# A change to a kernel

A Trainium2 kernel in Tile. Each change is traced through the code before it is run; then its result is given, and at the end why.

## The inputs

From the reference program:

~~~python
D_MODEL = 1024
BATCH = 1
SEQ = 1024
DEPTH = 1
D_RNN = D_MODEL
RNN_HEADS = 8
RNN_BLOCK = D_RNN // RNN_HEADS
RNN_CONV = 4
RG_C = 8.0
ATT_HEADS = 8
HEAD_DIM = 128
ATT_WIDTH = ATT_HEADS * HEAD_DIM
Q_BLOCK = 128
D_FF = 3 * D_MODEL
FFN_CONV = 3
EPS = 1e-6
IN_SPLITS = (D_RNN, D_RNN, ATT_WIDTH, ATT_WIDTH, ATT_WIDTH, D_MODEL, D_MODEL)
D_IN = sum(IN_SPLITS)
kernel_name = "hybrid_rglru_stickbreak_adaln_convffn"
_drawn_inputs = setup_inputs
def setup_inputs(seed: int = 0) -> dict:
    key = jax.random.key(seed)
    ks = jax.random.split(key, 24)
    n = jax.random.normal
    L, D = DEPTH, D_MODEL
    u = jax.random.uniform(ks[10], (L, D_RNN), minval=0.9, maxval=0.999)
    a0 = u ** (1.0 / RG_C)
    lam = jnp.log(a0) - jnp.log1p(-a0)
    return {
        "x": n(ks[0], (BATCH, SEQ, D), jnp.float32),
        "c": n(ks[1], (BATCH, D), jnp.float32),
        "ada_w": n(ks[2], (L, D, 6 * D), jnp.float32) * (0.5 * D ** -0.5),
        "ada_b": n(ks[3], (L, 6 * D), jnp.float32) * 0.01,
        "norm1_g": 1.0 + 0.05 * n(ks[4], (L, D), jnp.float32),
        "w_in": n(ks[5], (L, D, D_IN), jnp.float32) * D ** -0.5,
        "conv_w": n(ks[6], (L, RNN_CONV, D_RNN), jnp.float32) * RNN_CONV ** -0.5,
        "conv_b": n(ks[7], (L, D_RNN), jnp.float32) * 0.01,
        "rg_wa": n(ks[8], (L, RNN_HEADS, RNN_BLOCK, RNN_BLOCK), jnp.float32) * RNN_BLOCK ** -0.5,
        "rg_ba": n(ks[9], (L, D_RNN), jnp.float32) * 0.01,
        "rg_wx": n(ks[11], (L, RNN_HEADS, RNN_BLOCK, RNN_BLOCK), jnp.float32) * RNN_BLOCK ** -0.5,
        "rg_bx": n(ks[12], (L, D_RNN), jnp.float32) * 0.01,
        "rg_lambda": lam.astype(jnp.float32),
        "q_norm_g": 1.0 + 0.05 * n(ks[13], (L, HEAD_DIM), jnp.float32),
        "k_norm_g": 1.0 + 0.05 * n(ks[14], (L, HEAD_DIM), jnp.float32),
        "w_out": n(ks[15], (L, D, D), jnp.float32) * D ** -0.5,
        "norm2_g": 1.0 + 0.05 * n(ks[16], (L, D), jnp.float32),
        "ffn_up": n(ks[17], (L, D, 2 * D_FF), jnp.float32) * D ** -0.5,
        "ffn_conv_w": n(ks[18], (L, FFN_CONV, 2 * D_FF), jnp.float32) * FFN_CONV ** -0.5,
        "ffn_conv_b": n(ks[19], (L, 2 * D_FF), jnp.float32) * 0.01,
        "ffn_down": n(ks[20], (L, D_FF, D), jnp.float32) * D_FF ** -0.5,
    }
def setup_inputs(seed=0):
    import zlib
    import numpy as np
    out = dict(_drawn_inputs(seed))
    spreads = {}
    factors = {'ada_b': 2.856,
     'conv_b': 5.451,
     'rg_ba': 64.0,
     'rg_bx': 25.317,
     'q_norm_g': 8.0,
     'k_norm_g': 8.0,
     'ffn_conv_b': 8.0}
    for name, (base, spread) in spreads.items():
        noise = np.random.default_rng([zlib.crc32(name.encode()), seed]).standard_normal(out[name].shape)
        drawn = base * np.exp(spread * noise) if base else spread * noise
        out[name] = __import__('jax').numpy.asarray(drawn.astype(out[name].dtype))
    for name, factor in factors.items():
        out[name] = (out[name] * factor).astype(out[name].dtype)
    return out
~~~

## The kernel

This version passes the check below. Parts that the changes do not touch are left out, as marked.

~~~python
import math
from contextlib import ExitStack
import concourse.bass as bass
import concourse.tile as tile
from concourse import mybir
from concourse._compat import with_exitstack
from concourse.masks import make_identity
F32 = mybir.dt.float32
F32R = mybir.dt.float32r
I32 = mybir.dt.int32
BF16 = mybir.dt.bfloat16
AF = mybir.ActivationFunctionType
ALU = mybir.AluOpType
P = 128
S = 1024
D = 1024
NB = D // P
H2 = 512
HEADS = 8
DFF = 3072
NF = DFF // P
GRP = 6
EPS = 1e-6
RG_C = 8.0
COLS = [("g1", 8), ("cb", 8), ("ba", 8), ("bx", 8), ("lam", 8), ("g2", 8), ("gq", 1), ("gk", 1), ("cw", 32),
        ("ab", 48), ("fb", 48), ("fw", 144)]
BUFS = {"raw": 2, "wh": 4, "wl": 4, "pre": 4, "beta": 3, "sg": 4}
WHOLE = (5, 7)
AHEAD = 2000
@with_exitstack
def trunk(ctx, tc, x, x_t, c, cols, ada_t, w_in, rg_w, w_out, ffn_up, ffn_down, out):
    nc = tc.nc
    out = out[0]
    mm = nc.tensor.matmul
    act = nc.scalar.activation
    tt = nc.vector.tensor_tensor
    stt = nc.vector.scalar_tensor_tensor
    tsc = nc.vector.tensor_scalar
    cst = ctx.enter_context(tc.tile_pool(name="cst", bufs=1))
    A = ctx.enter_context(tc.tile_pool(name="A", bufs=32))
    B = ctx.enter_context(tc.tile_pool(name="B", bufs=8))
    wstack = ExitStack()
    W = wstack.enter_context(tc.tile_pool(name="W", bufs=2))
    def atile(name):
        return A.tile([P, H2], F32R, tag="a", name=name)
    def btile(name):
        return B.tile([P, S], F32, tag="b", name=name)
    def lo_of(out_, full, hi_):
        return tt(out=out_, in0=full, in1=hi_.bitcast(F32), op=ALU.subtract)
    ident = cst.tile([P, P], F32, name="ident")
    make_identity(nc, ident)
    sel = W.tile([P, 4, P], F32, tag="raw", name="sel").rearrange("p k m -> p (k m)")[:, :256].rearrange("p (a b) -> p a b", a=16)
    nc.gpsimd.memset(sel, 0.0)
    nc.gpsimd.affine_select(out=sel, in_=sel, compare_op=ALU.not_equal, fill=1.0, base=0,
                            pattern=[[1, 16], [-1, 16]], channel_multiplier=0)
    selr = cst.tile([P, 16, 16], F32R, name="selr")
    nc.vector.tensor_copy(selr, sel)
    par = cst.tile([P, sum(k for _, k in COLS)], F32, name="par")
    nc.sync.dma_start(par, cols)
    mod = cst.tile([P, 48], F32, name="mod")
    first, n0 = {}, 0
    for name, k in COLS:
        first[name] = n0
        n0 += k
    def col(name, j=0, k=1):
        return par[:, first[name] + j:first[name] + j + k]
    one = ExitStack()
    pp = one.enter_context(tc.tile_pool(name="m1p", bufs=1, space=bass.MemoryType.PSUM))
    cb = one.enter_context(tc.tile_pool(name="cb", bufs=1)).tile([P, D], F32, name="cb")
    gqs = cst.tile([P, 1], F32, name="gqs")
    def rsqrt(pool, src, p, n, scale, name):
        m = pool.tile([P, n], F32, tag="rs_m", name=name + "m", bufs=1)[:p]
        y = pool.tile([P, n], I32, tag="rs_y", name=name + "y", bufs=1)[:p]
        r = pool.tile([P, n], F32, tag="rs_r", name=name + "r", bufs=1)[:p]
        t = pool.tile([P, n], F32, tag="rs_t", name=name + "t", bufs=1)[:p]
# ... lines 76 to 79 left out
        for _ in range(3):
# ... lines 81 to 87 left out
    s1 = cst.tile([P, NB], F32, name="s1")
    s2 = cst.tile([P, NB], F32, name="s2")
    sp8 = cst.tile([P, NB], F32, name="sp8")
    nsp8 = cst.tile([P, NB], F32, name="nsp8")
    m1 = one.enter_context(tc.tile_pool(name="m1", bufs=1))
    def wsplit(w, j, n, name, ahead=AHEAD, lo_eng=None):
        kk = 4 // n
        parts = []
        with tc.high_priority(offset=ahead):
            for i in range(NB // kk):
                raw = W.tile([P, kk, n * P], F32, tag="raw", name=f"{name}r{i}", bufs=2)
                for b in range(n):
                    nc.sync.dma_start(raw[:, :, b * P:(b + 1) * P], w[j + b, :, kk * i:kk * i + kk, :])
                wh = W.tile([P, kk, n * P], F32R, tag="wh", name=f"{name}h{i}", bufs=4)
                wl = W.tile([P, kk, n * P], F32R, tag="wl", name=f"{name}l{i}", bufs=4)
                nc.scalar.copy(wh, raw)
                (lo_eng or nc.vector).tensor_tensor(out=wl, in0=raw, in1=wh.bitcast(F32), op=ALU.subtract)
                parts.append((wh, wl))
        return parts
    def dot(t, n):
        stt(out=t, in0=t, scalar=1.0, in1=cb, op0=ALU.mult, op1=ALU.mult, accum_out=mod[:, n:n + 1])
    def modulate(t, n):
        dot(t, n)
        tt(out=mod[:, n:n + 1], in0=mod[:, n:n + 1], in1=col("ab", n), op=ALU.add)
    def halves(t, hf):
        return t[:, hf * H2:(hf + 1) * H2]
    def gemm(acc, parts, hi, lo, hfs, ks=range(NB)):
        for k in ks:
            wh, wl = parts[k // 4]
            for i, (w, r) in enumerate(((wh, hi), (wh, lo), (wl, hi))):
                for hf in hfs:
                    mm(acc[hf], w[:, k % 4], r[k][hf], start=(k == 0 and i == 0), stop=(k == NB - 1 and i == 2))
    ab1 = cst.tile([P, NB], F32, name="ab1")
    nc.vector.tensor_scalar_add(ab1, col("ab", 8, 8), 1.0)
    ada_rows = ada_t.rearrange("(n p) k -> n p k", p=P)
    def load_modulation(j):
        if j == 0:
            both = m1.tile([P, 2, D], F32, tag="vh", name="ada0")
            sh, sc = both[:, 0], both[:, 1]
            nc.sync.dma_start(sc, ada_rows[8])
            nc.sync.dma_start(sh, ada_rows[0])
        elif j % 3 < 2:
            both = m1.tile([P, 2, D], F32, tag=("vh", "vl")[j % 3], name=f"ada{j}")
            nc.sync.dma_start(both, ada_t.rearrange("(n p) k -> p n k", p=P)[:, j:j + 9:8, :])
            sh, sc = both[:, 0], both[:, 1]
        else:
            sh = m1.tile([P, D], F32, tag="ah", name=f"ada{j}", bufs=2)
            sc = m1.tile([P, D], F32, tag="al", name=f"ada{8 + j}", bufs=2)
            nc.sync.dma_start(sc, ada_rows[8 + j])
            nc.sync.dma_start(sh, ada_rows[j])
        return sc, sh
    def scale_shift(j, sc, sh):
        if j:
            dot(sc, 8 + j)
        dot(sh, j)
        stt(out=s1[:, j:j + 1], in0=mod[:, 8 + j:9 + j], scalar=ab1[:, j:j + 1], in1=col("g1", j),
            op0=ALU.add, op1=ALU.mult)
        return tt(out=mod[:, j:j + 1], in0=mod[:, j:j + 1], in1=col("ab", j), op=ALU.add)
    def first_split(comp, rtag, htag, ltag, eng):
        parts = []
        for i in range(2):
            raw = (W if rtag == "raw" else m1).tile([P, 4, P], F32, tag=rtag, name=f"w{comp}_0r{i}", bufs=BUFS[rtag])
            nc.sync.dma_start(raw, w_in[comp * NB, :, 4 * i:4 * i + 4, :])
            wh = (W if htag == "wh" else m1).tile([P, 4, P], F32R, tag=htag, name=f"w{comp}_0h{i}", bufs=BUFS[htag])
            wl = (W if ltag == "wl" else m1).tile([P, 4, P], F32R, tag=ltag, name=f"w{comp}_0l{i}", bufs=BUFS[ltag])
            nc.scalar.copy(wh, raw)
            eng.tensor_tensor(out=wl, in0=raw, in1=wh.bitcast(F32), op=ALU.subtract)
            parts.append((wh, wl))
        return parts
    R2 = 32 + NB
    tmp = m1.tile([P, H2], F32, tag="prr", name="sel2f", bufs=4)[:, :NB * R2].rearrange("p (a b) -> p a b", a=NB)
    nc.gpsimd.memset(tmp, 0.0)
    for d in (0, 32):
        nc.gpsimd.affine_select(out=tmp, in_=tmp, compare_op=ALU.not_equal, fill=1.0, base=d,
                                pattern=[[1, NB], [-1, R2]], channel_multiplier=0)
    sel2 = m1.tile([P, H2], F32R, tag="prr", name="sel2", bufs=4)[:, :NB * R2].rearrange("p (a b) -> p a b", a=NB)
    nc.vector.tensor_copy(sel2, tmp)
    er = m1.tile([P, NB, P], F32R, tag="ada", name="er")[:R2]
# ... lines 166 to 168 left out
    eps = cst.tile([P, 1], F32, name="eps")
    nc.gpsimd.memset(eps, EPS)
    xnT = [btile(f"xnT{j}") for j in range(NB)]
    for j in range(NB):
        nc.sync.dma_start(xnT[j], x_t[j * P:(j + 1) * P, :])
    nc.sync.dma_start(cb, c.broadcast_to((P, D)))
    ada0 = load_modulation(0)
    first_w = {3: first_split(3, "raw", "wh", "wl", nc.gpsimd)}
    first_w[2] = first_split(2, "pre", "wh", "wl", nc.gpsimd)
    ada1 = load_modulation(1)
    first_w[6] = first_split(6, "pre", "beta", "sg", nc.gpsimd)
    st = pp.tile([P, H2], F32, tag="st", name="stx")[:R2, :P]
    with tc.high_priority(offset=AHEAD):
        for j in range(NB):
            sq = m1.tile([P, S], F32, tag="y", name=f"sq{j}", bufs=2)
# ... lines 184 to 187 left out
            else:
                sh = m1.tile([P, S], F32R, tag="ah", name=f"sh{j}", bufs=2)
                sl_ = m1.tile([P, S], F32R, tag="al", name=f"sl{j}", bufs=2)
                act(sh, xnT[j], AF.Square)
                if j in (1, 3, 6):
                    act(sq, xnT[j], AF.Square)
                else:
                    eng = nc.gpsimd if j % 2 == 0 else nc.vector
                    eng.tensor_tensor(out=sq, in0=xnT[j], in1=xnT[j], op=ALU.mult)
                lo_of(sl_, sq, sh)
# ... lines 198 to 203 left out
        def small(tag, dt=F32):
            return m1.tile([P, P], dt, tag=tag, name=f"x{tag}")[:R2]
# ... lines 206 to 212 left out
        tt(out=t_, in0=t_, in1=m, op=ALU.mult)
# ... lines 214 to 216 left out
        rbs = m1.tile([P, S], F32, tag="y", name="rbs", bufs=2)
        rb = [pp.tile([P, H2], F32, tag=tag, name=f"rb{tag}") for tag in ("st", "py")]
# ... lines 219 to 224 left out
    first_acc = {comp: [pp.tile([P, H2], F32, tag=tag, name=f"acc{comp}_0_{hf}", bufs=2) for hf in range(2)]
                 for comp, tag in ((3, "acc"), (2, "z"), (6, "tp"))}
    for j in range(NB):
        loaded = ada0 if j == 0 else ada1 if j == 1 else load_modulation(j)
        with ExitStack() as queued:
            for ins in (split_done,) if j == 0 else (after, done) if j == 1 else (los[j - 2], done):
                queued.enter_context(tc.issue_after(ins.ins))
            done = scale_shift(j, *loaded)
        with tc.high_priority(offset=AHEAD):
            if j > 0:
                nc.gpsimd.tensor_tensor(out=xnT[j], in0=xnT[j], in1=rbs, op=ALU.mult)
            for hf in range(2):
                sl = halves(xnT[j], hf)
                hi[j][hf] = atile(f"hh{j}_{hf}")
                lo[j][hf] = atile(f"hl{j}_{hf}")
                for dst in (hi[j][hf], sl):
                    act(dst, sl, AF.Identity, bias=mod[:, j:j + 1], scale=s1[:, j:j + 1])
# ... lines 242 to 247 left out
    tu = cst.tile([P, NB], F32, name="tu")
    ts_ = cst.tile([P, NB], F32, name="ts_")
    tz = cst.tile([P, NB], F32, name="tz")
# ... lines 251 to 254 left out
    tt(out=ts_, in0=ts_, in1=tu, op=ALU.mult)
    tt(out=tz, in0=ts_, in1=ts_, op=ALU.mult)
    nc.vector.memset(tu, 1.0 / 17)
    for m in (15, 13, 11, 9, 7, 5, 3, 1):
        tt(out=tu, in0=tu, in1=tz, op=ALU.mult)
        nc.vector.tensor_scalar_add(tu, tu, 1.0 / m)
    tt(out=tu, in0=tu, in1=ts_, op=ALU.mult)
# ... lines 262 to 267 left out
    dram = ctx.enter_context(tc.tile_pool(name="dr", bufs=1, space=bass.MemoryType.DRAM))
    ybd = dram.tile([HEADS, P, S], F32, name="ybd")
    gts = dram.tile([2, D], F32, name="gts")
    rkd = dram.tile([HEADS, S], F32, name="rkd")
    x2d = dram.tile([NB, P, D], F32, name="x2d")
    h2d = dram.tile([NB, P, H2], F32, name="h2d")
    td = dram.tile([NF, P, S], F32, name="td")
    def proj(comp, h, evac):
        parts = wsplit(w_in, comp * NB + h, 1, f"w{comp}_{h}") if h or comp not in first_acc else None
        for hf in range(2):
            if parts:
                acc = pp.tile([P, H2], F32, tag="acc", name=f"acc{comp}_{h}_{hf}", bufs=2)
                gemm({hf: acc}, parts, hi, lo, (hf,))
            else:
                acc = first_acc[comp][hf]
            with tc.high_priority(offset=AHEAD):
                evac(hf, acc)
    def pre(name):
        return m1.tile([P, H2], F32, tag="pre", name=name, bufs=4)
    def prr(name):
        return m1.tile([P, H2], F32R, tag="prr", name=name, bufs=4)
    def squares(st, base, hf, acc, nm):
        sh, sq, sl_ = prr(f"sh{nm}"), pre(f"sq{nm}"), prr(f"sl{nm}")
        act(sh, acc, AF.Square)
        act(sq, acc, AF.Square)
        lo_of(sl_, sq, sh)
        for s_ in (sh, sl_):
            for t in range(4):
                row = base + 4 * hf + t
                mm(st, selr[:, row], s_[:, t * P:(t + 1) * P], start=(row == 0 and s_ is sh),
                   stop=(row == 15 and s_ is sl_))
    def qk(h):
        st = pp.tile([P, H2], F32, tag="st", name=f"st{h}", bufs=1)[:16, :P]
        kg = [None, None]
        def evac_k(hf, acc):
            kg[hf] = pre(f"kg{h}_{hf}")
            act(kg[hf], acc, AF.Identity, scale=col("gk"))
            squares(st, 0, hf, acc, f"k{h}_{hf}")
        qh = B.tile([P, S], F32R, tag="b", name=f"qh{h}")
        ql = B.tile([P, S], F32R, tag="b", name=f"ql{h}")
        def evac_q(hf, acc):
            act(halves(qh, hf), acc, AF.Identity, scale=gqs)
            stt(out=halves(ql, hf), in0=acc, scalar=gqs, in1=halves(qh, hf).bitcast(F32),
                op0=ALU.mult, op1=ALU.subtract)
            squares(st, 8, hf, acc, f"q{h}_{hf}")
        proj(3, h, evac_k)
        proj(2, h, evac_q)
        with tc.high_priority(offset=AHEAD):
            r16 = rsqrt(m1, st, 16, P, 1.0 / P, f"r{h}")
            ptr = pp.tile([P, H2], F32, tag="st", name=f"rt{h}", bufs=1)[:, :16]
            nc.tensor.transpose(ptr, r16, ident[:16, :16])
            rkq = m1.tile([P, 24], F32, tag="rkq", name=f"rkq{h}", bufs=2)
            nc.vector.tensor_copy(rkq[:, 0:16], ptr)
            nc.vector.tensor_scalar_mul(rkq[:, 16:24], ptr[:, 8:16], -1.0)
            nc.sync.dma_start(rkd[h].rearrange("(t p) -> t p", p=P), r16[:NB])
            kh = B.tile([P, S], F32R, tag="b", name=f"kh{h}")
            kl = B.tile([P, S], F32R, tag="b", name=f"kl{h}")
            for hf in range(2):
                rb = m1.tile([P, H2], F32, tag="prr", name=f"rb{h}_{hf}", bufs=4)
                nc.sync.dma_start(rb, halves(rkd[h:h + 1], hf).broadcast_to((P, H2)))
                tt(out=kg[hf], in0=rb, in1=kg[hf], op=ALU.mult)
                nc.scalar.copy(halves(kh, hf), kg[hf])
                lo_of(halves(kl, hf), kg[hf], halves(kh, hf))
        return qh, ql, kh, kl, rkq
    def values(h):
        parts = wsplit(w_in, 4 * NB + h, 2, f"wv{h}")
        vh = m1.tile([P, NB, 2 * P], F32R, tag="vh", name=f"vh{h}")
        vl = m1.tile([P, NB, 2 * P], F32R, tag="vl", name=f"vl{h}")
        for tq in range(4):
            hf = tq // 2
            acc = pp.tile([P, H2], F32, tag="acc", name=f"accv{h}_{tq}", bufs=2)
            for k in range(NB):
                wh, wl = parts[k // 2]
                for t in range(2):
                    ts_ = slice((tq % 2 * 2 + t) * P, (tq % 2 * 2 + t + 1) * P)
                    for i, (r, w) in enumerate(((hi, wh), (hi, wl), (lo, wh))):
                        mm(acc[:, t * 2 * P:(t + 1) * 2 * P], r[k][hf][:, ts_], w[:, k % 2],
                           start=(k == 0 and i == 0 and t == 0),
# ... lines 346 to 352 left out
    def attention(h, y, qh, ql, kh, kl, rkq, vt):
        vh, vl = vt
        d0 = (h % 2) * P
        for g in range(NB // 2):
            nslab = (2 * g + 5) // 4
            ah = [m1.tile([P, 4, 2, P], F32R, tag="ah", name=f"ah{h}_{g}_{i}", bufs=2) for i in range(nslab)]
            al = [m1.tile([P, 4, 2, P], F32R, tag="al", name=f"al{h}_{g}_{i}", bufs=2) for i in range(nslab)]
            for e in range(2):
# ... lines 361 to 364 left out
                for i in range((qb + 4) // 4 - 1, -1, -1):
# ... lines 366 to 368 left out
                    z = pp.tile([P, H2], F32, tag="z", name=f"z{h}_{qb}_{i}", bufs=2)
# ... lines 370 to 372 left out
                    beta = m1.tile([P, H2], F32, tag="beta", name=f"beta{h}_{qb}_{i}", bufs=3)
                    st = m1.tile([P, H2 + 1], F32, tag="st", name=f"stk{h}_{qb}_{i}", bufs=3)
                    act(st[:, :n], z[:, :n], AF.Sigmoid, scale=rkq[:, 16 + qb:17 + qb])
                    act(beta[:, :n], z[:, :n], AF.Sigmoid, scale=rkq[:, 8 + qb:9 + qb])
                    if last:
                        for part, fill in ((st[:, n - P:n], 1.0), (beta[:, n - P:n], 0.0)):
                            nc.gpsimd.affine_select(out=part, in_=part, compare_op=ALU.is_gt, fill=fill, base=0,
                                                    pattern=[[-1, P]], channel_multiplier=1)
                    if last:
                        nc.gpsimd.memset(st[:, n:n + 1], 1.0)
                    else:
                        nc.gpsimd.tensor_copy(st[:, n:n + 1], right)
                    rev = st[:, 0:n][:, ::-1]
                    nc.vector.tensor_tensor_scan(out=rev, data0=rev, data1=rev,
                                                 initial=1.0 if last else right,
                                                 op0=ALU.mult, op1=ALU.bypass)
                    right = st[:, 0:1]
                    last_tt = tt(out=beta[:, :n], in0=beta[:, :n], in1=st[:, 1:n + 1], op=ALU.mult)
                    nk = n // P
                    tp = pp.tile([P, H2], F32, tag="tp", name=f"tp{h}_{qb}_{i}", bufs=2)
# ... lines 393 to 397 left out
            ada = m1.tile([P, D], F32, tag="ada", name=f"ada{h}_{g}")
            nc.sync.dma_start(ada, ada_rows[16 + 4 * h + g])
            with tc.issue_after(last_tt.ins):
                modulate(ada, 16 + 4 * h + g)
            py = pp.tile([P, H2], F32, tag="py", name=f"py{h}_{g}", bufs=1)
            nkb = 2 * g + 2
            for kb in range(nkb):
                e0 = 1 if kb == 2 * g + 1 else 0
                for i, (vv, aa) in enumerate(((vh, ah), (vh, al), (vl, ah))):
                    mm(py[:, e0 * P:2 * P], vv[:, kb, d0:d0 + P], aa[kb // 4][:, kb % 4, e0:2],
                       start=(kb == 0 and i == 0), stop=(kb == nkb - 1 and i == 2))
            nc.scalar.copy(y[:, 2 * g * P:(2 * g + 2) * P], py[:, :2 * P])
    def gate_b(h):
        sg = []
        def evac_g(hf, acc):
            g = m1.tile([P, H2], F32, tag="sg", name=f"sg{h}_{hf}", bufs=4)
            act(g, acc, AF.Sigmoid)
            sg.append(g)
        proj(6, h, evac_g)
        return sg
    def gate_row(i):
        n = (16, 40)[i]
        ptr = pp.tile([P, H2], F32, tag="st", name=f"gt{i}p", bufs=1)[:NB, :P]
        nc.tensor.transpose(ptr, mod[:, n:n + 8], ident)
        row = m1.tile([P, P], F32, tag="rs_m", name=f"gt{i}r")[:NB]
        nc.vector.tensor_copy(row, ptr)
        nc.sync.dma_start(gts[i].rearrange("(t p) -> t p", p=P), row)
    for h in range(HEADS):
        y = m1.tile([P, S], F32, tag="y", name=f"yb{h}", bufs=2)
        qkh = qk(h)
        if h % 2 == 0:
            sg = gate_b(h)
            vt = values(h)
            attention(h, y, *qkh, vt)
        else:
            attention(h, y, *qkh, vt)
            if h in (3, 7):
                gate_row(h // 7)
            sg = gate_b(h)
        for hf in range(2):
            tt(out=halves(y, hf), in0=halves(y, hf), in1=sg[hf], op=ALU.mult)
        nc.sync.dma_start(ybd[h], y)
    early_ga = []
    for h in range(4):
        early_ga.append(btile(f"ga{h}"))
        proj(5, h, lambda hf, acc: act(halves(early_ga[-1], hf), acc, AF.Sigmoid))
    stt(out=s2, in0=mod[:, 32:40], scalar=1.0, in1=col("g2", 0, 8), op0=ALU.add, op1=ALU.mult)
    one.close()
    banks = ExitStack()
    fps = banks.enter_context(tc.tile_pool(name="fps", bufs=2, space=bass.MemoryType.PSUM))
    def acc_tile(name):
        return fps.tile([P, S], F32, tag="acc", name=name, bufs=3)
    m3 = ctx.enter_context(tc.tile_pool(name="m3", bufs=2, side="right"))
    wo = [[None, None] for _ in range(NB)]
    with ExitStack() as both:
        wo1 = both.enter_context(tc.tile_pool(name="wo1", bufs=1))
        def wo_rows(k, tags=None):
            h_, l_ = [], []
            for hf in range(2):
                raw = W.tile([P, H2], F32, tag="raw", name=f"wor{k}_{hf}", bufs=2)
                nc.sync.dma_start(raw, w_out[k * P:(k + 1) * P, hf * H2:(hf + 1) * H2])
                for lst, nm in ((h_, "h"), (l_, "l")):
                    if tags:
                        tag, n = tags[len(h_) + len(l_)]
                        lst.append(m2.tile([P, H2], F32R, tag=tag, name=f"wo{nm}{k}_{hf}", bufs=n))
                    else:
                        lst.append(wo1.tile([P, H2], F32R, tag=f"wo{nm}{k}_{hf}", name=f"wo{nm}{k}_{hf}"))
                nc.scalar.copy(h_[hf], raw)
                lo_of(l_[hf], raw, h_[hf])
            wo[k] = (h_, l_)
        m2 = both.enter_context(tc.tile_pool(name="m2", bufs=2))
        def proj2(comp, h):
            parts = wsplit(w_in, comp * NB + h, 1, f"w{comp}_{h}")
            acc = acc_tile(f"acc{comp}_{h}")
            gemm([halves(acc, 0), halves(acc, 1)], parts, hi, lo, (0, 1))
            return acc
        def t2(tag, h, hf, dt=F32, bufs=2):
            return m2.tile([P, H2], dt, tag=tag, name=f"{tag}{h}_{hf}", bufs=bufs)
        order = [None]
        def act_next(*args, **kw):
            with tc.issue_after(order[0]) if order[0] is not None else ExitStack():
                order[0] = act(*args, **kw).ins
        def lru_head(h):
            acc = proj2(0, h)
            raw = m2.tile([P, 2, P], F32, tag="rg", name=f"rg{h}")
            nc.sync.dma_start(raw, rg_w[h])
            gh = m2.tile([P, 2, P], F32R, tag="rgh", name=f"rgh{h}")
            gl = m2.tile([P, 2, P], F32R, tag="rgl", name=f"rgl{h}")
            nc.scalar.copy(gh, raw)
            lo_of(gl, raw, gh)
            xcs = []
            with tc.high_priority(offset=AHEAD):
# ... lines 490 to 499 left out
            for hf in range(2):
                xh, xl = t2("xh", h, hf, F32R, 1), t2("xl", h, hf, F32R, 1)
                nc.gpsimd.tensor_scalar(out=xh, in0=xcs[hf], scalar1=1.0, scalar2=None, op0=ALU.mult)
                lo_of(xl, xcs[hf], xh)
                for i, (b, nm, lst) in enumerate((("ba", "r", rs), ("bx", "i", is_))):
                    pg = fps.tile([P, H2], F32, tag="px", name=f"pg{h}_{hf}_{b}", bufs=2)
# ... lines 506 to 518 left out
        def lru_tail(h, rs, is_, ths):
# ... lines 520 to 526 left out
            for hf in range(2):
# ... lines 528 to 530 left out
                nc.vector.tensor_tensor_scan(out=y, data0=as_[hf], data1=is_[hf],
                                             initial=0.0 if hf == 0 else hs[0][:, H2 - 1:H2],
                                             op0=ALU.mult, op1=ALU.add)
                hs.append(y)
            return hs
        def gate(comp, h, func):
            acc = proj2(comp, h)
            gs = []
            for hf in range(2):
                gs.append(t2(f"gate{comp}", h, hf))
                with tc.high_priority(offset=AHEAD):
                    act_next(gs[hf], halves(acc, hf), func)
            return gs
        gt1 = wo1.tile([P, D], F32, name="gt1", bufs=1)
        nc.sync.dma_start(gt1, gts[0:1].broadcast_to((P, D)))
        for h in range(HEADS):
            mix.append(btile(f"mix{h}"))
            nc.sync.dma_start(mix[h], ybd[h])
            head = lru_head(h)
            gelu = gate(1, h, AF.Gelu_apprx_tanh)
            hs = lru_tail(h, *head)
            ga = gate(5, h, AF.Sigmoid) if h >= len(early_ga) else [halves(early_ga[h], hf) for hf in range(2)]
            for g in (gelu, ga):
                for hf in range(2):
# ... lines 555 to 561 left out
        for hf in range(2):
            for k in range(NB):
                mh[k][hf] = atile(f"mh{k}_{hf}")
                ml[k][hf] = atile(f"ml{k}_{hf}")
                nc.scalar.copy(mh[k][hf], halves(mix[k], hf))
                lo_of(ml[k][hf], halves(mix[k], hf), mh[k][hf])
# ... lines 568 to 571 left out
        er4 = m3.tile([4, 4, P], F32R, name="er4", bufs=1)
        nc.vector.tensor_copy(er4, ident[:4, :4].unsqueeze(2).to_broadcast([4, 4, P]))
        x2 = []
        def out_block(t):
            hf, ts_ = t // 4, slice((t % 4) * P, (t % 4 + 1) * P)
            xt = btile(f"x2_{t}")
            nc.sync.dma_start(xt, x[t * P:(t + 1) * P, :])
            acc = acc_tile(f"ao{t}")
            for k in range(NB):
                wh, wl = wo[k]
                for i, (m, w) in enumerate(((mh, wh), (mh, wl), (ml, wh))):
                    for nf in range(2):
                        mm(halves(acc, nf), m[k][hf][:, ts_], w[nf],
                           start=(k == 0 and i == 0), stop=(k == NB - 1 and i == 2))
            for nf in range(2):
                og = m2.tile([P, H2], F32, tag="hs", name=f"og{t}_{nf}")
                tt(out=og, in0=halves(acc, nf), in1=halves(gt1, nf), op=ALU.mult)
                tt(out=halves(xt, nf), in0=og, in1=halves(xt, nf), op=ALU.add)
            x2.append(xt)
            nc.sync.dma_start(x2d[t], xt)
            junk = m2.tile([P, D], BF16, tag="hs", name=f"junk2_{t}")
            ss = m3.tile([P, 1], F32, tag="ss", name=f"ss2_{t}")
            act(junk, xt, AF.Square, accum_out=ss)
            r2 = rsqrt(m3, ss, P, 1, 1.0 / D, f"r2_{t}")
            nc.vector.tensor_copy(r4[hf][:, t % 4:t % 4 + 1], r2)
        r4 = [m3.tile([P, 4], F32, tag="r4", name=f"r4_{hf}") for hf in range(2)]
        def norm_rows(hf):
            pr = fps.tile([P, H2], F32, tag="px", name=f"pr{hf}", bufs=2)[:4, :P]
            nc.tensor.transpose(pr, r4[hf], ident)
            rh = m3.tile([4, P], F32R, tag="rh", name=f"rh{hf}", bufs=1)
            rl = m3.tile([4, P], F32R, tag="rl", name=f"rl{hf}", bufs=1)
            nc.vector.tensor_copy(rh, pr)
            lo_of(rl, pr, rh)
            pb = fps.tile([P, H2], F32, tag="px", name=f"pb{hf}", bufs=2)
            for u in range(4):
                mm(pb[:, u * P:(u + 1) * P], er4[:, u], rh, start=True, stop=False)
                mm(pb[:, u * P:(u + 1) * P], er4[:, u], rl, start=False, stop=True)
            rb2 = m3.tile([P, H2], F32, tag="rb2", name=f"rb2_{hf}", bufs=1)
            nc.scalar.copy(rb2, pb)
            return rb2
        def normed(hf, j, rb2, dst, rounded=None):
            px = fps.tile([P, H2], F32, tag="px", name=f"px2{hf}_{j}", bufs=2)
            for u in range(4):
                nc.tensor.transpose(px[:, u * P:(u + 1) * P], x2[4 * hf + u][:, j * P:(j + 1) * P], ident)
            tt(out=dst, in0=px, in1=rb2, op=ALU.mult)
            sc, sh = s2[:, j:j + 1], mod[:, 24 + j:25 + j]
            if rounded is not None:
                act(rounded, dst, AF.Identity, bias=sh, scale=sc)
            if rounded is None or j % 2 == 0:
                act(dst, dst, AF.Identity, bias=sh, scale=sc)
            else:
                tsc(out=dst, in0=dst, scalar1=sc, scalar2=sh, op0=ALU.mult, op1=ALU.add)
        Bm = {n: ([None] * 4, [None] * 4) for n in range(1, 8)}
        for t in range(4):
            out_block(t)
        rb2 = norm_rows(0)
        for n, j0 in ((1, 0), (2, 4)):
            for i in range(4):
                h_, l_ = atile(f"b{n}h{i}"), atile(f"b{n}l{i}")
                hn = m3.tile([P, H2], F32, tag="hn", name=f"hn0_{j0 + i}")
                normed(0, j0 + i, rb2, hn, h_)
                lo_of(l_, hn, h_)
                nc.sync.dma_start(h2d[j0 + i], hn)
                Bm[n][0][i], Bm[n][1][i] = h_, l_
        for t in range(4, NB):
            out_block(t)
    wstack.close()
    banks.close()
    H = ctx.enter_context(tc.tile_pool(name="H", bufs=24, reuse_waits="tile"))
    F = ctx.enter_context(tc.tile_pool(name="F", bufs=1, reuse_waits="tile"))
    fps = banks.enter_context(tc.tile_pool(name="ups", bufs=2, space=bass.MemoryType.PSUM, reuse_waits="tile"))
    def bank_tile(name):
        return fps.tile([P, H2], F32, tag="q", name=name, bufs=6)
    def htile(name, dt=F32R):
        return H.tile([P, H2], dt, tag="h", name=name)
    def raw_tile(name):
        return F.tile([P, H2], F32, tag="raw", name=name, bufs=11)
    def split(full, h_, l_, eng=None):
        nc.scalar.copy(h_, full)
        (eng or nc.vector).tensor_tensor(out=l_, in0=full, in1=h_.bitcast(F32), op=ALU.subtract)
    EARLY = 4
    ORDER = (1, 6, 5, 2, 7, 3, 4)
    raws, fulls, ups, ys, cs = {}, {}, {}, {}, {}
    def quarter(j, half, name):
        t = raw_tile(name)
        nc.sync.dma_start(t.rearrange("p (k m) -> p k m", k=4), ffn_up[j, :, 4 * half:4 * half + 4, :])
        return t
    def parts_of(f, n, eng=None):
        h_ = F.tile([P, H2], F32R, tag="wh", name=f"uh{f}_{n}", bufs=9)
        l_ = F.tile([P, H2], F32R, tag="wl", name=f"ul{f}_{n}", bufs=9)
        split(fulls[f][n], h_, l_, eng)
        ups[f, n] = h_, l_
    def products_of(f):
        return ORDER if f >= EARLY else tuple(n for n in ORDER if n > 2)
    def load(f):
        if f < NF:
            raws[f] = [quarter(j, half, f"a{i}{half}_{f}") for i, j in ((2, NF + f), (1, f)) for half in range(2)]
    def sums(f, step):
        if f >= NF:
            return
        sub = nc.gpsimd.tensor_tensor
        a21, a22, a11, a12 = raws[f]
        full = fulls.setdefault(f, {1: a11, 2: a12, 4: a22})
        if step == 0:
            full[5] = raw_tile(f"s1_{f}")
            sub(out=full[5], in0=a21, in1=a22, op=ALU.add)
        elif step == 1:
            full[6] = raw_tile(f"s2_{f}")
            sub(out=full[6], in0=full[5], in1=a11, op=ALU.subtract)
        elif step == 2:
            full[7] = a21
            sub(out=a21, in0=a11, in1=a21, op=ALU.subtract)
        else:
            full[3] = raw_tile(f"s4_{f}")
            sub(out=full[3], in0=a12, in1=full[6], op=ALU.subtract)
    def splits(f):
        if f >= NF:
            return []
        return [(lambda n=n: parts_of(f, n, nc.gpsimd if n in (2, 3, 4) else nc.vector)) for n in products_of(f)]
    def product(bank, w, n, first, last):
        for k in range(4):
            ks = slice(k * P, (k + 1) * P)
            for i, (a, b) in enumerate(((0, 0), (0, 1), (1, 0))):
                mm(bank, w[a][:, ks], Bm[n][b][k], start=(first and k == 0 and i == 0),
                   stop=(last and k == 3 and i == 2), skip_group_check=True)
    def early(f, bank):
        ys[f] = btile(f"yg{f}")
        with tc.high_priority(offset=AHEAD):
            fulls[f] = {n: quarter(f, n - 1, f"e{n}_{f}") for n in (1, 2)}
            for n in (1, 2):
                parts_of(f, n)
            del fulls[f]
        product(bank, ups[f, 1], 1, True, False)
        with tc.high_priority(offset=AHEAD):
            nc.scalar.copy(halves(ys[f], 1), bank)
        product(bank, ups[f, 2], 2, False, True)
        with tc.high_priority(offset=AHEAD):
            nc.scalar.copy(halves(ys[f], 0), bank)
    def conv_steps(f):
        if f < 0:
            return [lambda: None] * 7
        def taps(i, d):
            j, y = ((f, ys[f][0]), (NF + f, ys[f][1]))[i]
            if d == 0:
                cs[f, i] = btile(f"c{j}")
                act(cs[f, i], y, AF.Identity, bias=col("fb", j), scale=col("fw", 2 * 48 + j))
            else:
                stt(out=cs[f, i][:, d:], in0=y[:, :S - d], scalar=col("fw", (2 - d) * 48 + j), in1=cs[f, i][:, d:],
                    op0=ALU.mult, op1=ALU.add)
        def step0():
            taps(0, 0)
            taps(0, 1)
            taps(1, 0)
        def step4():
            taps(1, 2)
            act(cs[f, 0], cs[f, 0], AF.Gelu_apprx_tanh)
        def step5():
            tt(out=cs[f, 0], in0=cs[f, 0], in1=cs[f, 1], op=ALU.mult)
            nc.sync.dma_start(td[f], cs[f, 0])
        return [step0, lambda: taps(0, 2), lambda: None, lambda: taps(1, 1), step4, step5, lambda: None]
    def up(f):
        which = products_of(f)
        bank = {}
        if f >= EARLY:
            ys[f] = btile(f"yg{f}"), btile(f"yv{f}")
            bank[1] = bank[2] = bank_tile(f"au{f}_1")
        else:
            ys[f] = ys[f], btile(f"yv{f}")
        yg, yv = ys[f]
# ... lines 741 to 743 left out
        for slot, n in enumerate(ORDER):
            for a, b in ((6, 6), (5, 3), (7, 4)):
                if n == a:
                    bank[a] = bank[b] = bank_tile(f"au{f}_{a}")
            if n in which:
                product(bank[n], ups.pop((f, n)), n, n in (1, 6, 5, 7), n in (2, 6, 3, 4))
            if slot == 0:
                load(f + 2)
                sums(f + 1, 3)
            conv_[slot]()
            upto = -(-len(todo) * (slot + 1) // 7)
            for s_ in todo[done:upto]:
                s_()
            done = upto
            if slot in (3, 4, 5):
                sums(f + 2, slot - 3)
            if n == 1 and n in which:
                nc.scalar.copy(p1, bank[1])
            elif n == 2 and n in which:
                nc.scalar.copy(halves(yg, 0), bank[1])
            elif n == 6:
                tt(out=u, in0=bank[6], in1=p1, op=ALU.add)
            elif n == 5:
                tt(out=v, in0=bank[5], in1=u, op=ALU.add)
            elif n == 7:
                tt(out=v, in0=bank[7], in1=v, op=ALU.add)
            elif n == 3:
                tt(out=p1, in0=bank[5], in1=u, op=ALU.add)
            elif n == 4:
                tt(out=u, in0=bank[7], in1=u, op=ALU.add)
    rb2 = norm_rows(1)
    for f in range(EARLY):
        early(f, bank_tile(f"ae{f}"))
    with tc.high_priority(offset=AHEAD):
        back, second = {}, {}
        for i in range(4):
            for j in (i, 4 + i):
                second[j] = htile(f"n1_{j}", F32)
                normed(1, j, rb2, second[j])
        for i in range(4):
            for j in (i, 4 + i):
                back[j] = raw_tile(f"n0_{j}")
                nc.sync.dma_start(back[j], h2d[j])
            b11, b21, b12, b22 = back[i], back[4 + i], second[i], second[4 + i]
            def keep(n, full, tile_):
                Bm[n][0][i], Bm[n][1][i] = tile_(f"b{n}h{i}"), tile_(f"b{n}l{i}")
                split(full, Bm[n][0][i], Bm[n][1][i])
            t2_ = m3.tile([P, H2], F32, tag="hn", name=f"t2_{i}")
            tt(out=b11, in0=b12, in1=b11, op=ALU.subtract)
            tt(out=t2_, in0=b22, in1=b11, op=ALU.subtract)
            keep(6, t2_, atile)
            keep(5, b11, atile)
            nc.gpsimd.tensor_tensor(out=b12, in0=b22, in1=b12, op=ALU.subtract)
            nc.gpsimd.tensor_tensor(out=b21, in0=b21, in1=t2_, op=ALU.subtract)
            keep(7, b12, htile)
            keep(3, b22, htile)
            keep(4, b21, htile)
    with tc.high_priority(offset=AHEAD):
        load(0)
        load(1)
        for step in range(4):
            sums(0, step)
        for do in splits(0):
            do()
        for step in range(3):
            sums(1, step)
    with tc.manual_schedule():
        for f in range(NF):
            up(f)
        for do in conv_steps(NF - 1):
            do()
    banks.close()
    fps = ctx.enter_context(tc.tile_pool(name="dps", bufs=2, space=bass.MemoryType.PSUM, reuse_waits="tile"))
    gt2 = F.tile([P, D], F32, name="gt2", bufs=1)
    nc.sync.dma_start(gt2, gts[1:2].broadcast_to((P, D)))
    for t in range(NB):
        x2[t] = btile(f"x3_{t}")
        nc.sync.dma_start(x2[t], x2d[t])
    def down_parts(f):
        def two(kind):
            place = f % 9
            if place < 4:
                return atile(f"{kind}h{f}"), atile(f"{kind}l{f}")
            if place < 7:
                return htile(f"{kind}h{f}"), htile(f"{kind}l{f}")
            return tuple(F.tile([P, H2], F32R, tag=tag, name=f"{kind}{tag}{f}", bufs=9) for tag in ("wh", "wl"))
        ts, ds = [], []
        with tc.high_priority(offset=AHEAD):
            for hf in range(2):
                raw = raw_tile(f"tr{f}_{hf}")
                nc.sync.dma_start(raw, td[f][:, hf * H2:(hf + 1) * H2])
                ts.append(two(f"t{hf}"))
                split(raw, *ts[-1])
                raw = raw_tile(f"dr{f}_{hf}")
                nc.sync.dma_start(raw, ffn_down[f * P:(f + 1) * P, hf * H2:(hf + 1) * H2])
                nc.gpsimd.tensor_tensor(out=raw, in0=raw, in1=halves(gt2, hf), op=ALU.mult)
                ds.append(two(f"d{hf}"))
                split(raw, *ds[-1])
        return ts, ds
    def down(group, last):
        for t in range(NB):
            hf, ts_ = t // 4, slice((t % 4) * P, (t % 4 + 1) * P)
            if last and t >= NB - 2:
                parts = [(0,), (1,)]
                acc = [fps.tile([P, H2], F32, tag="px", name=f"ad{t}_{nf}", bufs=2) if t == NB - 1 else
                       halves(acc_tile(f"ad{t}_{nf}"), 0) for nf in range(2)]
            else:
                full = acc_tile(f"ad{t}_{group[0]}")
                acc, parts = [halves(full, 0), halves(full, 1)], [(0, 1)]
            for nfs in parts:
                for fi, f in enumerate(group):
                    ts, ds = dparts[f]
                    for i, (a, w) in enumerate(((0, 0), (0, 1), (1, 0))):
                        for nf in nfs:
                            mm(acc[nf], ts[hf][a][:, ts_], ds[nf][w], start=(fi == 0 and i == 0),
                               stop=(fi == len(group) - 1 and i == 2))
                cs = slice(nfs[0] * H2, (nfs[-1] + 1) * H2)
                with tc.high_priority(offset=AHEAD):
                    tt(out=x2[t][:, cs], in0=full if len(nfs) == 2 else acc[nfs[0]], in1=x2[t][:, cs], op=ALU.add)
                if last:
                    nc.sync.dma_start(out[t * P:(t + 1) * P, cs], x2[t][:, cs])
    dparts = {}
    for g0 in range(0, NF, GRP):
# ... lines 867 to 872 left out
    def blocks(w):
        return w.reshape(NB, P, -1, P).transpose(2, 1, 0, 3)
# ... lines 875 to 891 left out
def kernel(**inputs):
# ... lines 893 to 896 left out
    for name, a in lay_out(inputs).items():
        arrays[f"in_{name}_dram"] = a
        args.append(nc.dram_tensor(f"in_{name}_dram", a.shape, mybir.dt.from_np(a.dtype), kind="ExternalInput").ap())
    args.append(nc.dram_tensor("out_0_dram", (1, S, D), F32, kind="ExternalOutput").ap())
# ... lines 901 to 905 left out
~~~

## The check

Each version is built for the chip and then run in the instruction-level simulator with its race detector on. The run must end, and the outputs must be finite and agree with the reference within bounds. A version can fail by a data race, a semaphore race, a deadlock, NaN or inf, wrong values, a read of memory that it has not written, or a refusal by the build. The simulator fills memory that was never written with NaN and refuses most reads of bytes that still belong to an earlier tile. Tile gives a tile its slot at its first write; tiles of one tag take their slots in the order in which the code first writes them, while other ready work may be reordered; a deadlock over slots is found when the kernel is built. The race detector takes semaphore waits and drains, with what follows from them, as order. Queue order serves between TensorE's matmuls and transposes, except in the row-tile case below; on another engine it does not order a compute instruction's write after an earlier compute instruction's read, whatever the distance. It also counts as data races, when nothing orders them, two engines on one PSUM bank and 32-partition quadrant, reads included; two matmuls from different row tiles of one tiling mode into one bank and quadrant; and two Pool instructions in which different Q7 cores both read or both write the same 16 partitions, the cores being counted from each operand's start partition. A wait on an engine's compute instruction covers its earlier compute instructions. Most reads of SBUF or PSUM bytes last written under another tensor's name are refused, padding included.

## Change 1, to the kernel above

~~~diff
--- before.py
+++ after.py
@@ -39,8 +39,7 @@
     cst = ctx.enter_context(tc.tile_pool(name="cst", bufs=1))
     A = ctx.enter_context(tc.tile_pool(name="A", bufs=32))
     B = ctx.enter_context(tc.tile_pool(name="B", bufs=8))
-    wstack = ExitStack()
-    W = wstack.enter_context(tc.tile_pool(name="W", bufs=2))
+    W = ctx.enter_context(tc.tile_pool(name="W", bufs=2))
     def atile(name):
         return A.tile([P, H2], F32R, tag="a", name=name)
     def btile(name):
@@ -635,7 +634,6 @@
                 Bm[n][0][i], Bm[n][1][i] = h_, l_
         for t in range(4, NB):
             out_block(t)
-    wstack.close()
     banks.close()
     H = ctx.enter_context(tc.tile_pool(name="H", bufs=24, reuse_waits="tile"))
     F = ctx.enter_context(tc.tile_pool(name="F", bufs=1, reuse_waits="tile"))
@@ -644,21 +642,30 @@
         return fps.tile([P, H2], F32, tag="q", name=name, bufs=6)
     def htile(name, dt=F32R):
         return H.tile([P, H2], dt, tag="h", name=name)
+    BOTH = {"wh": (4, 5), "wl": (4, 5)}
+    taken = dict.fromkeys(BOTH, 0)
+    def f_tile(tag, name, dt=F32R):
+        in_w, in_f = BOTH[tag]
+        n, taken[tag] = taken[tag] % (in_w + in_f), taken[tag] + 1
+        if n < in_w:
+            return W.tile([P, H2], dt, tag=tag, name=name, bufs=in_w)
+        return F.tile([P, H2], dt, tag=tag, name=name, bufs=in_f)
     def raw_tile(name):
-        return F.tile([P, H2], F32, tag="raw", name=name, bufs=11)
+        return F.tile([P, H2], F32, tag="raw", name=name, bufs=10)
     def split(full, h_, l_, eng=None):
         nc.scalar.copy(h_, full)
         (eng or nc.vector).tensor_tensor(out=l_, in0=full, in1=h_.bitcast(F32), op=ALU.subtract)
     EARLY = 4
     ORDER = (1, 6, 5, 2, 7, 3, 4)
     raws, fulls, ups, ys, cs = {}, {}, {}, {}, {}
-    def quarter(j, half, name):
-        t = raw_tile(name)
+    def w_raw(name):
+        return W.tile([P, H2], F32, tag="raw", name=name, bufs=2)
+    def quarter(j, half, name, tile_=raw_tile):
+        t = tile_(name)
         nc.sync.dma_start(t.rearrange("p (k m) -> p k m", k=4), ffn_up[j, :, 4 * half:4 * half + 4, :])
         return t
     def parts_of(f, n, eng=None):
-        h_ = F.tile([P, H2], F32R, tag="wh", name=f"uh{f}_{n}", bufs=9)
-        l_ = F.tile([P, H2], F32R, tag="wl", name=f"ul{f}_{n}", bufs=9)
+        h_, l_ = f_tile("wh", f"uh{f}_{n}"), f_tile("wl", f"ul{f}_{n}")
         split(fulls[f][n], h_, l_, eng)
         ups[f, n] = h_, l_
     def products_of(f):
@@ -697,9 +704,9 @@
     def early(f, bank):
         ys[f] = btile(f"yg{f}")
         with tc.high_priority(offset=AHEAD):
-            fulls[f] = {n: quarter(f, n - 1, f"e{n}_{f}") for n in (1, 2)}
+            fulls[f] = {n: quarter(f, n - 1, f"e{n}_{f}", w_raw if f == 0 else raw_tile) for n in (1, 2)}
             for n in (1, 2):
-                parts_of(f, n)
+                parts_of(f, n, nc.gpsimd)
             del fulls[f]
         product(bank, ups[f, 1], 1, True, False)
         with tc.high_priority(offset=AHEAD):
@@ -775,29 +782,27 @@
     for f in range(EARLY):
         early(f, bank_tile(f"ae{f}"))
     with tc.high_priority(offset=AHEAD):
-        back, second = {}, {}
+        b11, b12, b22 = ([htile(f"n{n}_{i}", F32) for i in range(4)] for n in (11, 12, 22))
+        b21 = [raw_tile(f"n21_{i}") for i in range(4)]
+        def keep(n, i, full, tile_):
+            Bm[n][0][i], Bm[n][1][i] = tile_(f"b{n}h{i}"), tile_(f"b{n}l{i}")
+            split(full, Bm[n][0][i], Bm[n][1][i])
         for i in range(4):
-            for j in (i, 4 + i):
-                second[j] = htile(f"n1_{j}", F32)
-                normed(1, j, rb2, second[j])
+            nc.sync.dma_start(b11[i], h2d[i])
+            nc.sync.dma_start(b21[i], h2d[4 + i])
         for i in range(4):
-            for j in (i, 4 + i):
-                back[j] = raw_tile(f"n0_{j}")
-                nc.sync.dma_start(back[j], h2d[j])
-            b11, b21, b12, b22 = back[i], back[4 + i], second[i], second[4 + i]
-            def keep(n, full, tile_):
-                Bm[n][0][i], Bm[n][1][i] = tile_(f"b{n}h{i}"), tile_(f"b{n}l{i}")
-                split(full, Bm[n][0][i], Bm[n][1][i])
+            normed(1, i, rb2, b12[i])
+            normed(1, 4 + i, rb2, b22[i])
+        for i in range(4):
             t2_ = m3.tile([P, H2], F32, tag="hn", name=f"t2_{i}")
-            tt(out=b11, in0=b12, in1=b11, op=ALU.subtract)
-            tt(out=t2_, in0=b22, in1=b11, op=ALU.subtract)
-            keep(6, t2_, atile)
-            keep(5, b11, atile)
-            nc.gpsimd.tensor_tensor(out=b12, in0=b22, in1=b12, op=ALU.subtract)
-            nc.gpsimd.tensor_tensor(out=b21, in0=b21, in1=t2_, op=ALU.subtract)
-            keep(7, b12, htile)
-            keep(3, b22, htile)
-            keep(4, b21, htile)
+            tt(out=b11[i], in0=b12[i], in1=b11[i], op=ALU.subtract)
+            tt(out=t2_, in0=b22[i], in1=b11[i], op=ALU.subtract)
+            keep(6, i, t2_, atile)
+            nc.gpsimd.tensor_tensor(out=b21[i], in0=b21[i], in1=t2_, op=ALU.subtract)
+            nc.gpsimd.tensor_tensor(out=b12[i], in0=b22[i], in1=b12[i], op=ALU.subtract)
+        for n, full, tile_ in ((5, b11, atile), (7, b12, htile), (3, b22, htile), (4, b21, htile)):
+            for i in range(4):
+                keep(n, i, full[i], tile_)
     with tc.high_priority(offset=AHEAD):
         load(0)
         load(1)
@@ -826,7 +831,7 @@
                 return atile(f"{kind}h{f}"), atile(f"{kind}l{f}")
             if place < 7:
                 return htile(f"{kind}h{f}"), htile(f"{kind}l{f}")
-            return tuple(F.tile([P, H2], F32R, tag=tag, name=f"{kind}{tag}{f}", bufs=9) for tag in ("wh", "wl"))
+            return tuple(f_tile(tag, f"{kind}{tag}{f}") for tag in ("wh", "wl"))
         ts, ds = [], []
         with tc.high_priority(offset=AHEAD):
             for hf in range(2):
~~~

### Trace

1. Hunks in order.
- W moves from `wstack` to `ctx` and is never closed early. Tags: raw 2, wh 4, wl 4.
- `wstack.close()` goes.
- `f_tile` sends tags wh and wl through a cycle of nine: four in W, five in F.
- F's raw tag goes from `bufs=11` to `bufs=10`. `w_raw` uses W's two raw slots.
- `early`: f == 0 loads into `w_raw`; the low parts are subtracted on `nc.gpsimd`.
- The second-half block: b11 becomes an H tile as b12 and b22 already were, b21 stays in F raw, and `keep` is regrouped by n.
- `down_parts` takes wh and wl from `f_tile`.

2. Does W staying open overflow SBUF? Bytes per partition:
- A 32*2048 = 65536, B 8*4096 = 32768, H 24*2048 = 49152, W 10*2048 = 20480.
- F 20*2048 + 4096 (gt2) = 45056. Sum 212992.
- Printed cst tiles come to about 3360: ident 512, selr 1024, par 322 columns padded to 1312, mod 192, the rest small.
- m3 is about 9472: er4 2048, hn 4096, rb2 2048, rh and rl 1024, small ones 256.

The total is 225824, against 223776 before. The Trainium skill gives 224 KiB active, 229376 bytes, and about 208 KiB after descriptor scratch. The earlier total already exceeds the latter, so that reserve is evidently not fully taken here. Growth is 2048 bytes, with 3552 left under 229376. No refusal follows from this.

3. Are the new operands legal? `parts_of(f, n, nc.gpsimd)` subtracts SBUF from SBUF into SBUF, with no PSUM operand. The wh, wl and raw tiles in W are [P, 512] of 4-byte elements, the same bytes as the former [P, kk, n*P]. `t.rearrange("p (k m) -> p k m", k=4)` is valid on a `w_raw` tile. Legal.

4. Does the second-half arithmetic keep its values? For each i: b11 = b12 - b11, t2_ = b22 - b11, b21 = b21 - t2_, b12 = b22 - b12. The order of dependent reads matches the old code: t2_ reads the new b11, and b12 is overwritten after b11 has used it. b22 is unchanged when `keep(3, ...)` splits it. The bytes of b11 and b21 come from h2d, stored by `nc.sync.dma_start(h2d[j0 + i], hn)`; b12 and b22 come from `normed`. Each is written under its own name before its first read. The values agree.

5. H slots: 12 full tiles, then keep(7) 8, keep(3) 8, keep(4) 8, in 24 slots. After keep(7), 20 are taken; b11 (after keep 5) and b12 (after keep 7) return 8. keep(3) takes 8 of the 12 free. b22 then returns 4, leaving 8 for keep(4). It ends at exactly 24. In a ring, keep(3) reuses the b11 slots and keep(4) those of b12 and b22, all finished by then. A: 16 tiles for n = 1, 2 plus 16 for n = 6, 5 make 32; mh and ml are released by `out_block`. This closes.

6. wh/wl cycle in `up`: f holds seven, consumed in ORDER, and splits of f+1 are written in ORDER. Product `slot` precedes split `slot`, so live tiles stay near seven of nine, and the oldest goes first. In each sub-pool the reuse follows the same order. The eight early tiles end at their products. `down_parts`: f = 7, 8 use eight, f = 16 needs the group before it finished, as with nine slots in one pool. The driver lines are partly left out, and the capacity is unchanged.

7. F raw at the start: early f = 1..3 take six, b21 four, total ten. load(0) takes the early slots after the splits. load(1) may wait for b21, released by keep(4), which needs no raw slot. `sums(0, 3)` would be the eleventh tile after 4 + 4 + 2. For f = 0 `products_of` excludes 1 and 2, so variable `a11` ends at step 2 and gives its slot. No cycle.

8. F raw inside `tc.manual_schedule()`. At slot 0 of up(f): `load(f + 2)` then `sums(f + 1, 3)`, then one split from `todo`. The line that forms `todo` is left out; the call `splits(0)` before the loop implies that it holds the splits of f+1.
- up(0): f+1 = 1 is early. Its a11 is dead after step 2, leaving a21, a22, a12, s1, s2 (5). load(2) adds 4, making 9; s4_1 is the tenth. Fits.
- up(3): f+1 = 4 is not early. `ORDER` includes 1 and 2, so a11_4 and a12_4 must still be split. Live: a21, a22, a11, a12, s1, s2 (6). load(5) adds 4, making 10. `full[3] = raw_tile(f"s4_{f}")` is the eleventh.
- up(12): the same, 6 + 4 + 1 = 11.
- up(22): load(24) does nothing, so 7.

The old `bufs=11` was exactly this peak. The new ten are one short from up(3) on.

9. Can a slot appear for s4_4? All readers that free a tile are splits of f = 4, and the first, n = 1 on a11_4, is written after `sums(f + 1, 3)`. Splits of f = 3 all fell in up(2), so nothing older remains. If instructions are placed in code order, the Pool subtract writing s4_4 needs a slot whose release stands behind it in the order: a cycle the build finds. If only each engine's order is kept, the ACT copy and DVE subtract for a11_4 could run while Pool waits, and it would resolve. The block is named manual, and code order is what it plausibly fixes. W's two idle raw slots are not offered: `quarter` in `load` defaults to `raw_tile`.

10. Races: Tile orders all reuse across W and F, and h2d reads follow its writes. The regrouped block adds no PSUM access.

11. Weighing: space, H slots, arithmetic and the wh/wl cycle close. The raw tag is left needing eleven slots with ten in the fixed-order loop, first at up(3). The forecast is a slot deadlock at build, with doubt about whether the manual block lets other engines run ahead.

Verdict before the run: it deadlocks (chance of passing: 40 in 100).

### Result

The version passed the check.

## Why change 1 passed

A near version deadlocked:

~~~text
DeadlockException: Deadlock detected!
Tile s2_4_10253 (needed by I-10254, InstTensorTensor from kernel.py::685) is waiting for a slot of tag 'raw' of pool 'W' (bufs=2); all of that tag's slots are held by a21_3_10062, s1_4_10232.
If the tiles on a line above must be live at the same time, raise bufs= for their tag or give some of them another tag.
  line 904, in kernel: with tile.TileContext(nc, schedule_with_timeline_sim=True) as tc:
~~~

From that version to this one:

~~~diff
--- before.py
+++ after.py
@@ -643,5 +643,5 @@
     def htile(name, dt=F32R):
         return H.tile([P, H2], dt, tag="h", name=name)
-    BOTH = {"raw": (2, 9), "wh": (4, 5), "wl": (4, 5)}
+    BOTH = {"wh": (4, 5), "wl": (4, 5)}
     taken = dict.fromkeys(BOTH, 0)
     def f_tile(tag, name, dt=F32R):
@@ -652,5 +652,5 @@
         return F.tile([P, H2], dt, tag=tag, name=name, bufs=in_f)
     def raw_tile(name):
-        return f_tile("raw", name, F32)
+        return F.tile([P, H2], F32, tag="raw", name=name, bufs=10)
     def split(full, h_, l_, eng=None):
         nc.scalar.copy(h_, full)
@@ -659,6 +659,8 @@
     ORDER = (1, 6, 5, 2, 7, 3, 4)
     raws, fulls, ups, ys, cs = {}, {}, {}, {}, {}
-    def quarter(j, half, name):
-        t = raw_tile(name)
+    def w_raw(name):
+        return W.tile([P, H2], F32, tag="raw", name=name, bufs=2)
+    def quarter(j, half, name, tile_=raw_tile):
+        t = tile_(name)
         nc.sync.dma_start(t.rearrange("p (k m) -> p k m", k=4), ffn_up[j, :, 4 * half:4 * half + 4, :])
         return t
@@ -703,5 +705,5 @@
         ys[f] = btile(f"yg{f}")
         with tc.high_priority(offset=AHEAD):
-            fulls[f] = {n: quarter(f, n - 1, f"e{n}_{f}") for n in (1, 2)}
+            fulls[f] = {n: quarter(f, n - 1, f"e{n}_{f}", w_raw if f == 0 else raw_tile) for n in (1, 2)}
             for n in (1, 2):
                 parts_of(f, n, nc.gpsimd)
~~~

The tightest place is `full[3] = raw_tile(f"s4_{f}")`. In up(3), load(5) brings the live raw tiles to ten, and s4_4 wants an eleventh slot on Pool. It waits for the half named a10_4 (variable `a11`). The next readers of that half are its n = 1 split: `nc.scalar.copy(h_, full)` on ACT and, by `nc.gpsimd if n in (2, 3, 4) else nc.vector`, a subtract on DVE. Neither stands behind the Pool instruction, so the slot returns, and the wait costs only time.

The near version shows the opposite case. Its fixed cycle of 2 W and 9 F slots put a21_3, a10_3, s1_4 and s2_4 in W (counting from zero, tiles 33, 34, 44 and 45). By `name=f"a{i}{half}_{f}"`, a21_3 is variable `a22`, that is `full[4]`, last in `ORDER`. In up(2) the five splits are spread so that n = 4 comes at slot 5, while s2_4 is asked for at slot 4. The n = 4 low part is a Pool subtract, behind s2_4 on Pool: a cycle.

With all loop raw tiles in one F tag, any freed slot serves, and s2_4 never depends on that one. The rule, from code and message together: a slot wait resolves if the uses that release the slot can run without the waiter and without anything behind it on its own engine, directly or through other engines' instructions. The line that forms `todo` is not printed; the message fits this reading.

On a chip. No chip run of this version is shown, and a pass in the simulator leaves that open.

The trace in hindsight. Step 9 decided wrongly. It set out both cases, including that "the ACT copy and DVE subtract for a11_4 could run while Pool waits", then leaned on "code order is what it plausibly fixes" with nothing printed to support it. The five engines have separate instruction streams, as the architecture page of the Trainium skill says, and `splits` gives n = 1 to `nc.vector`. Following those two engines up to the split finds nothing that needs s4_4.

Step 8's counts hold: ten live, the eleventh wanted at up(3), the same at up(12). Its "one short" is true of the peak, but the deadlock that step 11 drew from it does not follow: a peak above the slot count is a wait, and a deadlock only if a use that releases the slot cannot run before the waiter or before something behind it on its engine, directly or through other engines' instructions. Steps 8 and 9 also use variable names as tile names; variable `a11` is the tile named a10_4. The byte sum in step 2 and the H count in step 5 recount correctly. No second fault was named.

To carry over. When a tag loses a slot or is divided between pools in a fixed cycle, find for each waiting tile the engine of its first write and the engines of the uses that release the slot; the danger is a releasing use that cannot run before the waiter or before something behind it on its engine, directly or through other engines' instructions, not the peak count alone.
